# A change to a kernel

A Trainium2 kernel in Tile for eight cores. Each change is traced through the code before it is run; then its result is given, and at the end why.

## The inputs

From the reference program:

~~~python
D_MODEL = 2048
BATCH = 1
SEQ = 256
DEPTH = 2
CTX_LEN = 256
GRID_W = 64
MIX_WIDTH = D_MODEL
F_GROUPS = 4
F_WIDTH = MIX_WIDTH // 4
F_GDIM = F_WIDTH // F_GROUPS
POOL_WINDOWS = (2, 4, 8, 16)
P_GROUPS = len(POOL_WINDOWS)
P_WIDTH = MIX_WIDTH // 4
P_GDIM = P_WIDTH // P_GROUPS
RET_WIDTH = MIX_WIDTH // 2
RET_HEADS = 8
RET_DK = RET_WIDTH // RET_HEADS
RET_CHUNK = 128
N_BRANCH = 3
ROPE_BASE = 10000.0
EPS = 1e-6
F_X_OFF = 0
F_G_OFF = F_X_OFF + F_WIDTH
P_X_OFF = F_G_OFF + F_WIDTH
P_G_OFF = P_X_OFF + P_WIDTH
R_Q_OFF = P_G_OFF + P_WIDTH
R_K_OFF = R_Q_OFF + RET_WIDTH
R_V_OFF = R_K_OFF + RET_WIDTH
R_G_OFF = R_V_OFF + RET_WIDTH
MG_OFF = R_G_OFF + RET_WIDTH
IN_WIDTH = MG_OFF + N_BRANCH * D_MODEL
kernel_name = "hybrid_fourier_pool_retention_dit"
_drawn_inputs = setup_float32
def setup_float32(seed: int = 0) -> dict:
    key = jax.random.key(0)
    ks = jax.random.split(key, 20)
    f32 = jnp.float32
    D = D_MODEL
    def nrm(k, shape, scale):
        return jax.random.normal(k, shape, f32) * scale
    base_decay = (5.0 + jnp.arange(RET_HEADS, dtype=f32)) * math.log(2.0)
    return {
        "x": nrm(ks[0], (BATCH, SEQ, D), 1.0),
        "c": nrm(ks[1], (BATCH, D), 1.0),
        "ctx": nrm(ks[2], (BATCH, CTX_LEN, D), 1.0),
        "c_ctx": nrm(ks[3], (D,), 1.0),
        "w_ada": nrm(ks[4], (DEPTH, D, 3 * D), D ** -0.5),
        "b_ada": nrm(ks[5], (DEPTH, 3 * D), 0.01),
        "norm_g": 1.0 + nrm(ks[6], (DEPTH, D), 0.02),
        "w_in": nrm(ks[7], (DEPTH, D, IN_WIDTH), D ** -0.5),
        "w_fourier": nrm(ks[8], (DEPTH, F_GROUPS, F_GDIM, F_GDIM), F_GDIM ** -0.5),
        "w_pool": nrm(ks[9], (DEPTH, P_GROUPS, P_GDIM, P_GDIM), P_GDIM ** -0.5),
        "pool_scale": 1.0 + nrm(ks[10], (DEPTH, P_WIDTH), 0.02),
        "ret_decay_logit": base_decay[None, None, :] + nrm(ks[11], (DEPTH, 2, RET_HEADS), 0.1),
        "w_up_fourier": nrm(ks[12], (DEPTH, F_WIDTH, D), F_WIDTH ** -0.5),
        "w_up_pool": nrm(ks[13], (DEPTH, P_WIDTH, D), P_WIDTH ** -0.5),
        "w_up_ret": nrm(ks[14], (DEPTH, RET_WIDTH, D), RET_WIDTH ** -0.5),
        "w_out": nrm(ks[15], (DEPTH, D, D), D ** -0.5),
        "final_norm_g": 1.0 + nrm(ks[16], (D,), 0.02),
    }
def setup_float32(seed=0):
    import zlib
    import numpy as np
    out = dict(_drawn_inputs(seed))
    spreads = {}
    factors = {'b_ada': 3.219, 'norm_g': 2.99, 'pool_scale': 7.593, 'final_norm_g': 2.909}
    for name, (base, spread) in spreads.items():
        noise = np.random.default_rng([zlib.crc32(name.encode()), seed]).standard_normal(out[name].shape)
        drawn = base * np.exp(spread * noise) if base else spread * noise
        out[name] = __import__('jax').numpy.asarray(drawn.astype(out[name].dtype))
    for name, factor in factors.items():
        out[name] = (out[name] * factor).astype(out[name].dtype)
    return out
def setup_inputs():
    return {k: jnp.asarray(v).astype(jnp.bfloat16) for k, v in setup_float32(0).items()}
~~~

## The kernel

This version passes the check below. Parts that the changes do not touch are left out, as marked.

~~~python
import math
import ml_dtypes
import numpy as np
from concourse import mybir
import concourse.bass as bass
ALL = ("core_a", "core_b", "hbm")
BF = mybir.dt.bfloat16
F32 = mybir.dt.float32
ACT = mybir.ActivationFunctionType
OP = mybir.AluOpType
AX = mybir.AxisListType
RG = [list(range(8))]
# ... lines 13 to 15 left out
DK = 128
# ... lines 17 to 24 left out
def _constants():
# ... lines 26 to 32 left out
    flag = np.zeros((8, 128, 2), np.float32)
    for r in range(8):
        if r < 4:
            a0, a1 = np.cos(ang_n) / 16, -np.sin(ang_n) / 16
            b_mat[r, :, 0] = np.cos(ang_c) / math.sqrt(128)
            b_mat[r, :, 1] = np.sin(ang_c) / math.sqrt(128)
            flag[r, :, 0] = 1.0
        else:
# ... lines 41 to 45 left out
            flag[r, :, 1] = 1.0
        a = np.concatenate([a0, a1], axis=1)
        a_mat[r] = a.reshape(2, 128, 512).transpose(1, 0, 2)
    cols = np.stack([N - 1 - c, N - 1 - 128 - c, c, 128 + c], axis=1)
    inv = 10000.0 ** (-np.arange(32) / 32.0)
    pos = np.stack([t // 64, t % 64])
    d = np.arange(128)
    ang = pos[d // 64] * inv[d % 32][:, None]
    rot = np.zeros((128, 128))
    for x in range(128):
        if (x % 64) < 32:
            rot[x, x + 32] = -1
        else:
            rot[x, x - 32] = 1
    cf = np.concatenate([cols, np.cos(ang), np.sin(ang)], axis=1)
    cb = np.concatenate([rot.T, np.eye(128), np.ones((128, 128))], axis=1)
    return dict(
        a=a_mat.reshape(8 * 128, 1024).astype(bf),
        b=b_mat.reshape(8 * 128, 384).astype(bf),
        flag=flag.reshape(8 * 128, 2),
        cf=np.ascontiguousarray(cf, np.float32),
        cb=np.ascontiguousarray(cb).astype(bf),
    )
def kernel(tc, ins, outs):
    with (
        tc.sbuf_pool(name="cst", bufs=1) as cp,
        tc.sbuf_pool(name="wk", bufs=1) as wk,
        tc.sbuf_pool(name="wts", bufs=1) as wp,
        tc.psum_pool(name="ps", bufs=1) as pp,
        tc.manual_schedule(engines={mybir.EngineType.PE, mybir.EngineType.SP}),
    ):
        _body(tc, ins, outs, cp, wk, wp, pp)
def _body(tc, ins, outs, cp, wk, wp, pp):
    nc = tc.nc
# ... lines 80 to 88 stand in the diff
    av = [ins["w_ada"][l].rearrange("(k p) c -> p k c", p=128) for l in range(2)]
    def mmt(shape=(128, 512), dt=F32):
        return pp.tile(list(shape), dt, name="mm", tag="mm", bufs=5)
    def aux(shape, dt=F32):
        return pp.tile(list(shape), dt, name="aux", tag="aux", bufs=3)
    def w256(dt=BF, shape=(128, 16, 256), name="w256"):
        return wp.tile(list(shape), dt, name=name, tag="w256", bufs=8)
    def wkt(shape, dt, name, bufs=1):
        return wk.tile(list(shape), dt, name=name, tag=name, bufs=bufs)
    SYNC = mybir.DependencyInfo(mybir.DependencyClass.Sync, mybir.DependencyReason.DATA)
    chain = []
    def ld2(t, src, col, w):
# ... lines 101 to 157 stand in the diff
        ld2(rg, wv[l], pid * 128 + 5120, 128)
        ld2(fg, wv[l], fpo + 512, 128)
    gw, upw, outw = {}, {}, {}
    def load_gate(l, b):
        t = gw[l, b] = w256(name="wgate")
        ld2(t, wv[l], pid * 256 + 6144 + b * 2048, 256)
    def load_up(l):
        t = upw[l] = w256(name="wup")
        ld(t[:, 0:4, :], ins["w_up_fourier"][l].rearrange("(k p) c -> p k c", p=128))
        ld(t[:, 4:8, :], ins["w_up_pool"][l].rearrange("(k p) c -> p k c", p=128))
        ld(t[:, 8:16, :], ins["w_up_ret"][l].rearrange("(k p) c -> p k c", p=128))
    def load_out(l):
        t = outw[l] = w256(name="wout")
# ... lines 171 to 211 stand in the diff
        t = wkt([128, w], F32, f"nt{w}", 2)
        V.tensor_scalar(xx[:], in_, 1.0 / n, EPS, OP.mult, OP.add)
        V.tensor_scalar(out.bitcast(i32), xx[:].bitcast(i32), 1, None, OP.logical_shift_right)
        V.tensor_scalar(out.bitcast(i32), out.bitcast(i32), -1, 0x5F3759DF, OP.mult, OP.add)
        for _ in range(2):
            V.tensor_tensor(t[:], out, out, OP.mult)
            V.scalar_tensor_tensor(t[:], t[:], -0.5, xx[:], OP.mult, OP.mult)
            V.scalar_tensor_tensor(out, t[:], 1.5, out, OP.add, OP.mult)
    def row_of(cols):
        dg = wkt([128, 2, 128], F32, "dg", 2)
        rb = aux([128, 256])
        for tt in range(2):
            V.tensor_scalar(dg[:, tt], idf[:], cols[:, tt : tt + 1], None, OP.mult)
        for tt in range(2):
            PE.matmul(rb[:, tt * 128 : (tt + 1) * 128], lhsT=onef[:], rhs=dg[:, tt], start=True, stop=True)
        return rb
    def ag(dst, src, stream, pat="R p f -> S p R f"):
        with tc.collective(replica_groups=RG, shared_outs=[dst], sems=1, stream=stream) as cc:
            (recv,) = cc.sems
            inc = cc.remote_dma_broadcast_einops(dst, src, remote_sem=recv, repeat=pat)
            cc.wait_inc(recv, inc, acquire=[dst])
    idf = cp.tile([128, 128], F32, name="idf")
    onef = cp.tile([128, 128], F32, name="onef")
    V.memset(onef[:], 1.0)
    V.tensor_copy(idf[:], idb)
    colp = aux([128, 80], BF)
# ... lines 238 to 244 stand in the diff
    nlg = cp.tile([128, 4], F32, name="nlg")
    lsc = cp.tile([128, 1], F32, name="lsc")
    V.memset(lsc[:], -0.5 * math.log(DK))
    V.tensor_scalar(lx[:], lgt[:], -1.0, None, OP.mult)
    V.tensor_tensor(lx[:], lx[:], lgt[:], OP.min)
    S.activation(l1[:], lx[:], ACT.Exp)
    V.tensor_scalar(l1[:], l1[:], 1.0, None, OP.add)
    S.activation(l1[:], l1[:], ACT.Ln)
# ... lines 253 to 314 stand in the diff
            dst = hT[:, k, s * 256 : (s + 1) * 256]
            src = tps[k // 4][:, k % 4]
            shift = modg[:, k // 2, (k % 2) * 2 + s : (k % 2) * 2 + s + 1]
            if k % 2:
                S.activation(dst, src, ACT.Identity, bias=shift, scale=a0[:, k, s : s + 1])
            else:
                V.tensor_scalar(dst, src, a0[:, k, s : s + 1], shift, OP.mult, OP.add)
    mod = [cp.tile([128, 3, 2, 2], F32, name=f"mod{l}") for l in range(2)]
    col = cp.tile([128, 80], F32, name="col")
    def gemv_mm(l, j):
        ps = aux([128, 2, 2])
        for dt in range(2):
            for k in range(16):
                PE.matmul(
                    ps[:, dt, :],
                    lhsT=ada[l, j][:, k, dt * 128 : (dt + 1) * 128],
                    rhs=sc[:, :, k],
                    start=k == 0,
                    stop=k == 15,
# ... lines 334 to 353 stand in the diff
    a0v = a0[:].rearrange("p (r t) v -> p r t v", t=2)
    for v in range(2):
        V.scalar_tensor_tensor(a0v[:, :, :, v], mg[:, :, 1, :, v], 1.0, g0, OP.add, OP.mult)
    modulate(0, tps0)
    def channel_matrices():
        for l in range(2):
            ps = aux([128, 2, 128])
            PE.matmul(ps[:, 0], lhsT=cB[:, 0], rhs=wfp[:, l, 0], start=True, stop=False)
            PE.matmul(ps[:, 0], lhsT=cB[:, 2], rhs=wfp[:, l, 1], start=False, stop=True)
            PE.matmul(ps[:, 1], lhsT=cB[:, 1], rhs=wfp[:, l, 0], start=True, stop=True)
            b = cp.tile([128, 2, 128], BF, name=f"bm{l}")
            V.tensor_copy(b[:], ps[:])
            bmat.append(b)
            p = cp.tile([128, 1], F32, name=f"psc{l}")
            V.tensor_scalar(p[:], col[:, 76 + l : 77 + l], flag[:, 1:2], flag[:, 0:1], OP.mult, OP.add)
            psc.append(p)
    def own_residual():
        for s in range(2):
            tp = aux([128, 2, 256], BF)
            for dt in range(2):
                for tt in range(2):
                    PE.transpose(
                        tp[:, dt, tt * 128 : (tt + 1) * 128], xown[:, s, tt, dt * 128 : (dt + 1) * 128], idb
                    )
            t = cp.tile([128, 2, 256], BF, name=f"xTo{s}")
            V.tensor_copy(t[:], tp[:])
            xTo.append(t)
    def colmm(w, h, n):
        ps = mmt((128, n))
        for k in range(16):
            PE.matmul(ps[:], lhsT=w(k), rhs=h(k), start=k == 0, stop=k == 15)
        return ps
    def rope_a(ps):
        kb = wkt([128, 256], BF, "ropeb", 2)
        S.activation(kb[:], ps, ACT.Copy)
        t1 = wkt([128, 256], F32, "rope1", 2)
        V.tensor_tensor(t1[:], ps, cos, OP.mult)
        return kb, t1
    def rope_b(kb, t1, name):
        rp = aux([128, 256])
        PE.matmul(rp[:], lhsT=rot, rhs=kb[:], start=True, stop=True)
        t2 = wkt([128, 256], F32, "rope2", 1)
        V.tensor_tensor(t2[:], rp[:], sin, OP.mult)
        o = wkt([128, 256], BF, name, 1)
        V.tensor_tensor(o[:], t1[:], t2[:], OP.add)
        return o
    def state_mm(l, ktok, vtok):
        kd = wkt([128, 2, 2, 128], BF, "kd", 1)
        for jt in range(2):
            for d in range(2):
                V.tensor_scalar(kd[:, d, jt], ktok(jt), dcol[l][:, 2 * d + jt : 2 * d + jt + 1], None, OP.mult)
        def rest():
            sp = aux([128, 2, 128])
            for d in range(2):
                for jt in range(2):
                    PE.matmul(sp[:, d], lhsT=kd[:, d, jt], rhs=vtok(jt), start=jt == 0, stop=jt == 1)
            st = wkt([128, 2, 128], BF, "state", 1)
# ... lines 411 to 418 stand in the diff
                sp[:, jt * 256 : (jt + 1) * 256], lhsT=kT[:, jt * 128 : (jt + 1) * 128], rhs=qT[:], start=True, stop=True
            )
        pm = wkt([128, 512], BF, "pm", 1)
        V.tensor_tensor(pm[:], sp[:], dmask[l][:], OP.mult)
        if state is not None:
            qd = wkt([128, 2, 256], BF, "qd", 1)
            for d in range(2):
                V.tensor_tensor(qd[:, d], qT[:], drow[l][:, d], OP.mult)
        ua = aux([128, 512])
        for tt in range(2):
            PE.matmul(ua[:], lhsT=uv[:, tt, 0:128], rhs=cA[:, tt, :], start=tt == 0, stop=tt == 1)
        uab = wkt([128, 512], BF, "uab", 1)
        S.activation(uab[:], ua[:], ACT.Copy)
        yield
        op = aux([128, 256])
        for jt in range(2):
            PE.matmul(
                op[:],
                lhsT=uv[:, jt, 128:256],
                rhs=pm[:, jt * 256 : (jt + 1) * 256],
                start=jt == 0,
                stop=state is None and jt == 1,
            )
        if state is not None:
            for d in range(2):
                PE.matmul(op[:], lhsT=state[:, d], rhs=qd[:, d], start=False, stop=d == 1)
        sq = wkt([128, 256], BF, "sqo", 1)
        S.activation(sq[:], op[:], ACT.Square)
        zf = aux([128, 256])
        for t in range(2):
            PE.matmul(zf[:], lhsT=bmat[l][:, t], rhs=uab[:, t * 256 : (t + 1) * 256], start=t == 0, stop=t == 1)
        yield
        so = aux([128, 2])
        for tt in range(2):
# ... lines 453 to 465 stand in the diff
            for k in range(16):
                PE.matmul(ps[:], lhsT=gw[l, b][:, k, dt * 128 : (dt + 1) * 128], rhs=h(k), start=k == 0, stop=k == 15)
                if k == 7:
                    yield
            S.activation(tg[:, b, dt, :], ps[:], ACT.Tanh, scale=0.5)
            yield
    def run(gen, n=10**6):
        for _ in range(n):
            if next(gen, StopIteration) is StopIteration:
                return
    def up(l, gz, tg, gm, dts, streams):
        for g, dtg in enumerate(dts):
            m = wkt([128, len(dtg), 256], BF, f"m{len(dtg)}", 2)
            for i, dt in enumerate(dtg):
                ps = mmt((128, 2, 256))
                pr = mmt((128, 256))
                for dst, k0, k1 in ((ps[:, 0], 0, 4), (ps[:, 1], 4, 8), (pr[:], 8, 16)):
                    for k in range(k0, k1):
                        rhs = gz[:, k, 0:256] if k < 8 else gz[:, k - 8, 256:512]
                        PE.matmul(
                            dst, lhsT=upw[l][:, k, dt * 128 : (dt + 1) * 128], rhs=rhs, start=k == k0, stop=k == k1 - 1
                        )
                t0 = wkt([128, 256], BF, "mt0", 2)
                t1 = wkt([128, 256], BF, "mt1", 2)
                t2 = wkt([128, 256], BF, "mt2", 2)
                V.scalar_tensor_tensor(t0[:], tg[:, 0, dt], 1.0, ps[:, 0], OP.add, OP.mult)
                V.scalar_tensor_tensor(t1[:], tg[:, 1, dt], 1.0, ps[:, 1], OP.add, OP.mult)
                V.tensor_tensor(t0[:], t0[:], t1[:], OP.add)
                V.scalar_tensor_tensor(t2[:], tg[:, 2, dt], 1.0, pr[:], OP.add, OP.mult)
                V.tensor_tensor(m[:, i], t0[:], t2[:], OP.add)
            ag(gm[g][:], m[:].rearrange("p a b -> p (a b)"), streams[g])
            yield
    gh = [cp.tile([128, 2, 2], F32, name=f"gh{l}") for l in range(2)]
    a1 = cp.tile([128, 2, 2], F32, name="a1")
    def out0(s, gm, x1, ssg, stream):
        ps = mmt((128, 2, 256))
        sq = wkt([128, 2, 256], BF, "qd", 1)
        for dt in range(2):
            for j, k in enumerate(list(range(0, 16, 2)) + list(range(1, 16, 2))):
                PE.matmul(
                    ps[:, dt],
                    lhsT=outw[0][:, k, dt * 128 : (dt + 1) * 128],
# ... lines 508 to 511 left out
        for dt in range(2):
            V.scalar_tensor_tensor(x1[:, dt], ps[:, dt], gh[0][:, dt, s : s + 1], xTo[s][:, dt], OP.mult, OP.add)
            S.activation(sq[:, dt], x1[:, dt], ACT.Square)
        yield
        pss = aux([128, 2])
        for tt in range(2):
            for dt in range(2):
                PE.matmul(
                    pss[:, tt : tt + 1],
                    lhsT=sq[:, dt, tt * 128 : (tt + 1) * 128],
                    rhs=oneb[:, 0:1],
                    start=dt == 0,
                    stop=dt == 1,
                )
        ssp = wkt([128, 2], F32, f"ssp{s}", 1)
        V.tensor_copy(ssp[:], pss[:])
        ag(ssg[:], ssp[:], stream)
    def norm1(s, ssg, x1, gx, stream):
        rr = wkt([128, 2], F32, "rrn", 2)
        V.tensor_reduce(rr[:], ssg[:].rearrange("p r t -> p t r"), AX.X, OP.add)
        rq = wkt([128, 2], F32, "rrm", 2)
        rsqrt(rq[:], rr[:], D)
        yield
        rb = row_of(rq)
        pay = wkt([128, 2, 256], BF, f"pay{s}", 1)
        t = wkt([128, 2, 256], F32, "hn", 1)
        for dt in range(2):
            V.scalar_tensor_tensor(t[:, dt], x1[:, dt], a1[:, dt, s : s + 1], rb[:], OP.mult, OP.mult)
            V.tensor_scalar(pay[:, dt], t[:, dt], mod[1][:, 0, dt, s : s + 1], None, OP.add)
        ag(gx[:], pay[:].rearrange("p a b -> p (a b)"), stream)
    def gbuf(tag, w=512):
        return cp.tile([128, 8, w], BF, name=tag, tag=tag, bufs=1)
    gz = [gbuf("gB"), gbuf("gA")]
    gmx = gbuf("gC")
    gmc = [gbuf(f"gm1{d}", 256) for d in range(2)]
    x1 = [cp.tile([128, 2, 256], F32, name=f"x1{s}") for s in range(2)]
    tg = [cp.tile([128, 3, 2, 256], BF, name=f"tg{s}") for s in range(2)]
# ... lines 549 to 558 stand in the diff
    S.activation(kTc[:], kps[:, 0:256], ACT.Copy)
    rk = rope_a(kps[:, 256:512])
    qps = colmm(lambda k: wq[:, k, :], hj, 512)
    qTc = wkt([128, 256], BF, "qT0")
    S.activation(qTc[:], qps[:, 0:256], ACT.Copy)
    rq_ = rope_a(qps[:, 256:512])
    kTx = rope_b(*rk, "kT1")
    uv = wkt([128, 4, 256], BF, "uv")
    def uvmm(t, lhs, w, dst, eng):
        ps = mmt((128, 256))
        for k in range(16):
            PE.matmul(ps[:], lhsT=lhs(k), rhs=w(k), start=k == 0, stop=k == 15)
        if eng:
            V.tensor_copy(dst, ps[:])
        else:
            S.activation(dst, ps[:], ACT.Copy)
    for t in range(4):
        uvmm(
            t,
            lambda k: hT[:, k, t * 128 : (t + 1) * 128],
            lambda k: uvk[:, k, 0:256],
            uv[:, t],
            t % 2,
        )
        if t == 0:
            qTx = rope_b(*rq_, "qT1")
        if t == 1:
            ktp = aux([128, 2, 128], BF)
            for jt in range(2):
                PE.transpose(ktp[:, jt], kTc[:, jt * 128 : (jt + 1) * 128], idb)
            st0 = state_mm(0, lambda jt: ktp[:, jt], lambda jt: uv[:, jt, 128:256])
        if t == 2:
            channel_matrices()
    ps = colmm(lambda k: wrg[:, k, :], hj, 512)
    srg = wkt([128, 512], BF, "srg")
# ... lines 594 to 601 stand in the diff
    ORD = [(b, dt) for b in range(3) for dt in range(2)]
    gx_f = gates(0, lambda k: hT[:, k, 256:512], tg[1], ORD)
    gc_f = gates(0, lambda k: hT[:, k, 0:256], tg[0], ORD)
    next(mx)
    run(gx_f, 1)
    next(mx)
    run(gx_f, 2)
    run(mx)
    next(mc)
    run(gx_f, 1)
    next(mc)
    run(gx_f, 1)
    next(mc)
    run(gx_f, 2)
    run(mc)
    run(gx_f)
    own_residual()
    run(up(0, gz[1], tg[1], [gmx], [(0, 1)], "d"))
    run(gc_f, 2)
    gemv_out(0, 2, gemv_mm(0, 2))
    V.tensor_scalar(gh[0][:], mod[0][:, 2], 0.5, None, OP.mult)
    run(gc_f, 4)
    gemv_out(1, 1, gemv_mm(1, 1))
    gemv_out(1, 2, gemv_mm(1, 2))
    V.tensor_scalar(gh[1][:], mod[1][:, 2], 0.5, None, OP.mult)
    for dt in range(2):
        V.tensor_scalar(a1[:, dt], mod[1][:, 1, dt], 1.0, col[:, 78 + dt : 79 + dt], OP.add, OP.mult)
    ox = out0(1, lambda k: gmx[:, k // 2, (k % 2) * 256 : (k % 2) * 256 + 256], x1[1], ssg[1], "b")
    next(ox)
    run(gc_f, 1)
    run(ox)
    gemv_out(1, 0, gemv_mm(1, 0))
    run(gc_f, 3)
    gxb = gbuf("gA")
    nx = norm1(1, ssg[1], x1[1], gxb, "a")
    next(nx)
    run(gc_f, 1)
    run(nx)
    run(gc_f)
    run(up(0, gz[0], tg[0], gmc, [(0,), (1,)], "cd"))
    uvk, wq, wrg, wfg = p1w[1]
    hx = lambda k: gxb[:, k // 2, (k % 2) * 256 : (k % 2) * 256 + 256]
    kps = colmm(lambda k: uvk[:, k, 256:384], hx, 256)
    rk = rope_a(kps[:])
    qps = colmm(lambda k: wq[:, k, :], hx, 256)
    rq_ = rope_a(qps[:])
    kTx = rope_b(*rk, "kT1")
    uv = wkt([128, 4, 256], BF, "uv")
    for t in range(2):
        uvmm(t, lambda k: hx(k)[:, t * 128 : (t + 1) * 128], lambda k: uvk[:, k, 0:256], uv[:, t], 0)
        if t == 0:
            qTx = rope_b(*rq_, "qT1")
    oc = out0(0, lambda k: gmc[k % 2][:, k // 2, :], x1[0], ssg[0], "b")
    next(oc)
    ps = colmm(lambda k: wrg[:, k, :], hx, 256)
    srg = wkt([128, 512], BF, "srg")
    S.activation(srg[:, 0:256], ps[:], ACT.Silu)
    run(oc)
    ps = colmm(lambda k: wfg[:, k, :], hx, 256)
    sfg = wkt([128, 512], BF, "sfg")
    S.activation(sfg[:, 0:256], ps[:], ACT.Silu)
    ORD1 = [(b, dt) for dt in range(2) for b in range(3)]
    g1 = gates(1, hx, tg[1], ORD1)
    run(g1, 2)
    gcb = gbuf("gB")
    nx = norm1(0, ssg[0], x1[0], gcb, "c")
    next(nx)
    run(g1, 1)
    run(nx)
    run(g1, 3)
    gr = wkt([128, 256], F32, "grow")
    rb = row_of(gh[1][:, :, 1])
    V.tensor_copy(gr[:], rb[:])
    x1t = wk.tile([128, 2, 256], F32, name="x1t", tag="x1t", bufs=1)
    for tt in range(2):
        tp = aux([128, 256])
        for dt in range(2):
            PE.transpose(tp[:, dt * 128 : (dt + 1) * 128], x1[1][:, dt, tt * 128 : (tt + 1) * 128], idf[:])
        V.tensor_copy(x1t[:, tt], tp[:])
    hc = lambda k: gcb[:, k // 2, (k % 2) * 256 : (k % 2) * 256 + 256]
    for t in range(2):
        uvmm(t, lambda k: hc(k)[:, t * 128 : (t + 1) * 128], lambda k: uvk[:, k, 128:384], uv[:, 2 + t], 0)
# ... lines 684 to 691 stand in the diff
    run(g1, 1)
    next(mx)
# ... lines 694 to 727 stand in the diff
~~~

## The check

Each version is built for the chip and then run in the instruction-level simulator with its race detector on. The run must end, and the outputs must be finite and agree with the reference within bounds. A version can fail by a data race, a semaphore race, a deadlock, NaN or inf, wrong values, a read of memory that it has not written, or a refusal by the build. The simulator fills memory that was never written with NaN and refuses most reads of bytes that still belong to an earlier tile. Tile gives a tile its slot at its first write; tiles of one tag take their slots in the order in which the code first writes them, while other ready work may be reordered; a deadlock over slots is found when the kernel is built.

## Change 1, to the kernel above

~~~diff
--- before.py
+++ after.py
@@ -80,9 +80,6 @@
     V, S, PE, SP, G = nc.vector, nc.scalar, nc.tensor, nc.sync, nc.gpsimd
     K = _constants()
     cten = {n: nc.inline_tensor(a, name="cst" + n) for n, a in K.items()}
-    pid = SP.partition_id()
-    pid4 = pid % 4
-    fpo = pid * 128 + (pid // 4) * 512
     i32 = mybir.dt.int32
     x_in, ctx_in = ins["x"], ins["ctx"]
     wv = [ins["w_in"][l].rearrange("(k p) c -> p k c", p=128) for l in range(2)]
@@ -101,57 +98,52 @@
         for h in range(2):
             ks = slice(h * 8, h * 8 + 8)
             ld(t[:, ks], src[:, ks, bass.ds(col, w)])
-    def ld(out, in_, depth=2):
+    def ld(out, in_, depth=2, after=None):
         i = SP.dma_start(out=out, in_=in_)
         if len(chain) >= depth:
             tc.add_manual_dep(i.ins, chain[-depth].ins.name, SYNC, reason="bounded DMA queue")
+        if after is not None:
+            tc.add_manual_dep(i.ins, after.ins.name, SYNC, reason="the gather goes first")
         chain.append(i)
         return i
     cb = cp.tile([128, 384], BF, name="cb")
     rot, idb, oneb = cb[:, 0:128], cb[:, 128:256], cb[:, 256:384]
     stage = cp.tile([80, 128], BF, name="stage")
     raw = [w256(shape=(128, 2, 2048), name="raw") for _ in range(2)]
+    for tt in range(2):
+        ld(raw[0][:, tt, :], ctx_in[0, tt * 128 : (tt + 1) * 128, :])
+    pid = SP.partition_id()
+    pid4 = pid % 4
+    fpo = pid * 128 + (pid // 4) * 512
     lgt = cp.tile([128, 4], BF, name="lgt")
+    cf = cp.tile([128, 516], F32, name="cf")
+    ccol, cos, sin = cf[:, 0:4], cf[:, 4:260], cf[:, 260:516]
     S.dma_start(out=stage[0:16, :], in_=ins["c"][0].rearrange("(k p) -> k p", p=128))
     S.dma_start(out=stage[16:32, :], in_=ins["c_ctx"].rearrange("(k p) -> k p", p=128))
     S.dma_start(out=cb[:], in_=cten["cb"][:, :])
     S.dma_start(out=lgt[:], in_=ins["ret_decay_logit"].rearrange("l d h -> (l d h)").partition_broadcast(128))
-    S.dma_start(out=stage[32:64, :], in_=ins["norm_g"].rearrange("l (k p) -> (l k) p", p=128))
-    cf = cp.tile([128, 516], F32, name="cf")
-    ccol, cos, sin = cf[:, 0:4], cf[:, 4:260], cf[:, 260:516]
-    S.dma_start(out=cf[:, 0:4], in_=cten["cf"][:, 0:4])
-    for tt in range(2):
-        ld(raw[0][:, tt, :], ctx_in[0, tt * 128 : (tt + 1) * 128, :])
     ada = {}
-    def load_ada(l, j):
+    def load_ada(l, j, depth=2):
         t = ada[l, j] = w256(name="ada")
         for h in range(2):
-            ld(t[:, h * 8 : h * 8 + 8], av[l][:, h * 8 : h * 8 + 8, bass.ds(pid * 256 + j * 2048, 256)])
-    load_ada(0, 1)
-    load_ada(0, 0)
-    for l in range(2):
-        for j in range(3):
-            SP.dma_start(
-                out=stage[64 + l * 6 + j * 2 : 66 + l * 6 + j * 2, :],
-                in_=ins["b_ada"][l, bass.ds(pid * 256 + j * 2048, 256)].rearrange("(k p) -> k p", p=128),
-            )
-    for l in range(2):
-        SP.dma_start(
-            out=stage[76 + l : 77 + l, :],
-            in_=ins["pool_scale"][l, bass.ds(pid4 * 128, 128)].rearrange("(k p) -> k p", p=128),
-        )
+            ld(t[:, h * 8 : h * 8 + 8], av[l][:, h * 8 : h * 8 + 8, bass.ds(pid * 256 + j * 2048, 256)], depth)
+    load_ada(0, 1, 3)
+    bav = ins["b_ada"].rearrange("l (j c) -> (l j) c", j=3)
+    for k in range(2):
+        SP.dma_start(out=stage[64 + k * 6 : 70 + k * 6, :], in_=bav[:, bass.ds(pid * 256 + k * 128, 128)])
+    load_ada(0, 0, 3)
+    for tt in range(2):
+        ld(raw[1][:, tt, :], x_in[0, tt * 128 : (tt + 1) * 128, :], 3)
+    SP.dma_start(out=stage[76:78, :], in_=ins["pool_scale"][:, bass.ds(pid4 * 128, 128)])
     SP.dma_start(out=stage[78:80, :], in_=ins["norm_g"][1, bass.ds(pid * 256, 256)].rearrange("(k p) -> k p", p=128))
-    for tt in range(2):
-        ld(raw[1][:, tt, :], x_in[0, tt * 128 : (tt + 1) * 128, :])
     p1w = [None, None]
-    def load_p1(l):
+    def load_p1(l, after=None):
         uvk = wp.tile([128, 16, 384], BF, name="uvk", tag="uvk", bufs=1)
         q, rg, fg = (wp.tile([128, 16, 128], BF, name=n, tag="w128", bufs=4) for n in ("wq", "wrg", "wfg"))
         p1w[l] = uvk, q, rg, fg
         for h in range(2):
             ks = slice(h * 8, h * 8 + 8)
-            ld(uvk[:, ks, 256:384], wv[l][:, ks, bass.ds(pid * 128 + 3072, 128)])
-        yield
+            ld(uvk[:, ks, 256:384], wv[l][:, ks, bass.ds(pid * 128 + 3072, 128)], 2 if l else 4, after)
         ld2(q, wv[l], pid * 128 + 2048, 128)
         ld2(uvk[:, :, 128:256], wv[l], pid * 128 + 4096, 128)
         ld2(uvk[:, :, 0:128], wv[l], fpo, 128)
@@ -171,41 +163,6 @@
         src = ins["w_out"][l].rearrange("(k p) c -> p k c", p=128)
         for h in range(2):
             ld(t[:, h * 8 : h * 8 + 8], src[:, h * 8 : h * 8 + 8])
-    lp = load_p1(0)
-    next(lp)
-    for _ in lp:
-        pass
-    SP.dma_start(out=cf[:, 4:516], in_=cten["cf"][:, 4:516])
-    cA = cp.tile([128, 2, 512], BF, name="cA")
-    cB = cp.tile([128, 3, 128], BF, name="cB")
-    flag = cp.tile([128, 2], F32, name="flag")
-    SP.dma_start(out=cA[:].rearrange("p a b -> p (a b)"), in_=cten["a"][bass.ds(pid * 128, 128), :])
-    SP.dma_start(out=cB[:].rearrange("p a b -> p (a b)"), in_=cten["b"][bass.ds(pid * 128, 128), :])
-    SP.dma_start(out=flag[:], in_=cten["flag"][bass.ds(pid * 128, 128), :])
-    wfp = cp.tile([128, 2, 2, 128], BF, name="wfp")
-    for l in range(2):
-        for n, w in enumerate(("w_fourier", "w_pool")):
-            SP.dma_start(out=wfp[:, l, n], in_=ins[w][l, bass.ds(pid4, 1)].rearrange("a p c -> p (a c)"))
-    for b in range(3):
-        load_gate(0, b)
-    load_up(0)
-    xown = wkt([128, 2, 2, 256], BF, "x1t")
-    for s, src in enumerate((ctx_in, x_in)):
-        ld(xown[:, s], src[0, :, bass.ds(pid * 256, 256)].rearrange("(t p) c -> p t c", p=128))
-    load_ada(0, 2)
-    load_ada(1, 1)
-    load_ada(1, 2)
-    load_out(0)
-    load_ada(1, 0)
-    lp = load_p1(1)
-    for _ in lp:
-        pass
-    fgrow = cp.tile([128, 256], BF, name="fgrow")
-    SP.dma_start(out=fgrow[:], in_=ins["final_norm_g"][bass.ds(pid * 256, 256)].partition_broadcast(128))
-    for b in range(3):
-        load_gate(1, b)
-    load_up(1)
-    load_out(1)
     def rsqrt(out, in_, n):
         w = out.shape[-1]
         xx = wkt([128, w], F32, f"nx{w}", 2)
@@ -238,7 +195,19 @@
     PE.transpose(colp[:, 0:32], stage[0:32, :], idb[0:32, 0:32])
     sc = cp.tile([128, 2, 16], BF, name="sc")
     S.activation(sc[:].rearrange("p a b -> p (a b)"), colp[:, 0:32], ACT.Silu)
+    S.dma_start(out=cf[:, 0:4], in_=cten["cf"][:, 0:4])
+    S.dma_start(out=stage[32:64, :], in_=ins["norm_g"].rearrange("l (k p) -> (l k) p", p=128))
     dmask, drow, dcol, bmat, psc, xTo = [], [], [], [], [], []
+    scr = cp.tile([128, 4, 512], F32, name="scr", tag="gC", bufs=1)
+    scd = cp.tile([128, 2, 2, 256], i32, name="scd", tag="gB", bufs=1)
+    G.iota(scd[:, 0], [[-128, 2], [1, 256]], base=0, channel_multiplier=-1)
+    G.iota(scd[:, 1, 0], [[1, 256]], base=1, channel_multiplier=0)
+    G.iota(scd[:, 1, 1], [[-1, 256]], base=256, channel_multiplier=0)
+    dif, crow, du, dw = (scr[:, i] for i in range(4))
+    G.tensor_copy(dif, scd[:, 0].rearrange("p a b -> p (a b)"))
+    G.tensor_scalar(du, dif, 0.0, None, OP.max)
+    G.tensor_scalar(dw, dif, 0.0, None, OP.min)
+    G.tensor_copy(crow, scd[:, 1].rearrange("p a b -> p (a b)"))
     lx = cp.tile([128, 4], F32, name="lx")
     l1 = cp.tile([128, 4], F32, name="l1")
     lg = cp.tile([128, 4], F32, name="lg")
@@ -253,62 +222,40 @@
     V.tensor_scalar(lg[:], lgt[:], 0.0, None, OP.min)
     V.tensor_tensor(lg[:], lg[:], l1[:], OP.subtract)
     V.tensor_scalar(nlg[:], lg[:], -1.0, None, OP.mult)
-    scr = cp.tile([128, 4, 512], F32, name="scr", tag="gC", bufs=1)
-    scd = cp.tile([128, 2, 2, 256], i32, name="scd", tag="gB", bufs=1)
-    G.iota(scd[:, 0], [[-128, 2], [1, 256]], base=0, channel_multiplier=-1)
-    G.iota(scd[:, 1, 0], [[1, 256]], base=1, channel_multiplier=0)
-    G.iota(scd[:, 1, 1], [[-1, 256]], base=256, channel_multiplier=0)
-    dif, crow, du, dw = (scr[:, i] for i in range(4))
-    G.tensor_copy(dif, scd[:, 0].rearrange("p a b -> p (a b)"))
-    G.tensor_scalar(du, dif, 0.0, None, OP.max)
-    G.tensor_scalar(dw, dif, 0.0, None, OP.min)
-    G.tensor_copy(crow, scd[:, 1].rearrange("p a b -> p (a b)"))
-    for l in range(2):
-        m = cp.tile([128, 512], F32, name=f"dm{l}")
-        V.tensor_scalar(m[:], du, lg[:, 2 * l : 2 * l + 1], None, OP.mult)
-        V.scalar_tensor_tensor(m[:], dw, nlg[:, 2 * l + 1 : 2 * l + 2], m[:], OP.mult, OP.add)
-        S.activation(m[:], m[:], ACT.Exp, bias=lsc[:, 0:1])
-        for jt in range(2):
-            dg_ = m[:, jt * 384 : jt * 384 + 128]
-            V.scalar_tensor_tensor(dg_, idf[:], DK**-0.5, dg_, OP.mult, OP.add)
-        dmask.append(m)
-        r = cp.tile([128, 2, 256], F32, name=f"dr{l}")
-        w = cp.tile([128, 4], F32, name=f"dc{l}")
-        for d in range(2):
-            g1_ = lg[:, 2 * l + d : 2 * l + d + 1]
-            S.activation(r[:, d], crow[:, d * 256 : d * 256 + 256], ACT.Exp, scale=g1_, bias=lsc[:, 0:1])
-            S.activation(w[:, 2 * d : 2 * d + 2], ccol[:, 2 * d : 2 * d + 2], ACT.Exp, scale=g1_)
-        drow.append(r)
-        dcol.append(w)
     hT = cp.tile([128, 16, 512], BF, name="hT")
     ssq = cp.tile([128, 4], F32, name="ssq")
     rsx = cp.tile([128, 4], F32, name="rsx")
-    def prep(s):
+    sqh = cp.tile([128, 4, 2], F32, name="sqh")
+    def squares(s):
         for tt in range(2):
             t = s * 2 + tt
-            junk = hT[:, t * 4 : t * 4 + 4, :].rearrange("p a b -> p (a b)")
-            src = raw[s][:, tt, :]
-            if s and tt:
-                S.activation(junk, src, ACT.Square, accum_out=ssq[:, t : t + 1])
-            else:
-                V.tensor_tensor_reduce(junk, src, src, 1.0, 0.0, OP.mult, OP.add, ssq[:, t : t + 1])
+            for h in range(2):
+                if h and not s:
+                    continue
+                cs = slice(h * 1024, (h + 1) * 1024) if s else slice(0, 2048)
+                w = cs.stop - cs.start
+                junk = hT[:, t * 4 : t * 4 + 4, :].rearrange("p a b -> p (a b)")[:, cs]
+                src = raw[s][:, tt, cs]
+                if h:
+                    S.activation(junk, src, ACT.Square, accum_out=sqh[:, t, h : h + 1])
+                else:
+                    V.tensor_tensor_reduce(
+                        junk, src, src, 1.0, 0.0, OP.mult, OP.add, sqh[:, t, 0:1] if s else ssq[:, t : t + 1]
+                    )
+    def normal(s):
+        if s:
+            V.tensor_tensor(ssq[:, 2:4], sqh[:, 2:4, 0], sqh[:, 2:4, 1], OP.add)
         rsqrt(rsx[:, 2 * s : 2 * s + 2], ssq[:, 2 * s : 2 * s + 2], D)
         for tt in range(2):
             t = s * 2 + tt
-            src = raw[s][:, tt, :]
-            if s and tt:
-                S.activation(src, src, ACT.Copy, scale=rsx[:, t : t + 1])
-            else:
-                V.tensor_scalar(src, src, rsx[:, t : t + 1], None, OP.mult)
-    def transposes(s):
-        tps = []
+            V.tensor_scalar(raw[s][:, tt, :], raw[s][:, tt, :], rsx[:, t : t + 1], None, OP.mult)
+    def transposes(s, tps):
         for k4 in range(4):
-            tp = mmt((128, 4, 256), BF)
+            tp = tps[k4]
             for kk in range(4):
                 for tt in range(2):
                     k = k4 * 4 + kk
                     PE.transpose(tp[:, kk, tt * 128 : (tt + 1) * 128], raw[s][:, tt, k * 128 : (k + 1) * 128], idb)
-            tps.append(tp)
         return tps
     def modulate(s, tps):
         for k in range(16):
@@ -334,20 +281,73 @@
                 )
         return ps
     def gemv_out(l, j, ps):
-        c0 = 64 + l * 6 + j * 2
+        c0 = 64 + l * 3 + j
         for s in range(2):
-            V.tensor_tensor(mod[l][:, j, :, s], ps[:, :, 1 - s], col[:, c0 : c0 + 2], OP.add)
-    prep(0)
+            w = V.tensor_tensor(mod[l][:, j, :, s], ps[:, :, 1 - s], col[:, c0 : c0 + 7 : 6], OP.add)
+        return w
+    squares(0)
+    def tables():
+        for l in range(2):
+            m = cp.tile([128, 512], F32, name=f"dm{l}")
+            V.tensor_scalar(m[:], du, lg[:, 2 * l : 2 * l + 1], None, OP.mult)
+            V.scalar_tensor_tensor(m[:], dw, nlg[:, 2 * l + 1 : 2 * l + 2], m[:], OP.mult, OP.add)
+            S.activation(m[:], m[:], ACT.Exp, bias=lsc[:, 0:1])
+            for jt in range(2):
+                dg_ = m[:, jt * 384 : jt * 384 + 128]
+                V.scalar_tensor_tensor(dg_, idf[:], DK**-0.5, dg_, OP.mult, OP.add)
+            dmask.append(m)
+            r = cp.tile([128, 2, 256], F32, name=f"dr{l}")
+            w = cp.tile([128, 4], F32, name=f"dc{l}")
+            for d in range(2):
+                g1_ = lg[:, 2 * l + d : 2 * l + d + 1]
+                S.activation(r[:, d], crow[:, d * 256 : d * 256 + 256], ACT.Exp, scale=g1_, bias=lsc[:, 0:1])
+                S.activation(w[:, 2 * d : 2 * d + 2], ccol[:, 2 * d : 2 * d + 2], ACT.Exp, scale=g1_)
+            drow.append(r)
+            dcol.append(w)
+    tables()
+    normal(0)
     ps1 = gemv_mm(0, 1)
+    ps0 = gemv_mm(0, 0)
     colp2 = aux([128, 80], BF)
     PE.transpose(colp2[:, :], stage[:, :], idb[0:80, 0:80])
     V.tensor_copy(col[:], colp2[:])
     gemv_out(0, 1, ps1)
-    tps0 = transposes(0)
-    gemv_out(0, 0, gemv_mm(0, 0))
+    modw = gemv_out(0, 0, ps0)
+    tps0 = transposes(0, [mmt((128, 4, 256), BF) for _ in range(4)])
     modg = cp.tile([128, 8, 8], F32, name="modg")
     ag(modg[:], mod[0][:, 0:2].rearrange("p a b c -> p (a b c)"), "a")
-    prep(1)
+    load_p1(0, modw)
+    SP.dma_start(out=cf[:, 4:516], in_=cten["cf"][:, 4:516])
+    cA = cp.tile([128, 2, 512], BF, name="cA")
+    cB = cp.tile([128, 3, 128], BF, name="cB")
+    flag = cp.tile([128, 2], F32, name="flag")
+    SP.dma_start(out=cA[:].rearrange("p a b -> p (a b)"), in_=cten["a"][bass.ds(pid * 128, 128), :])
+    SP.dma_start(out=cB[:].rearrange("p a b -> p (a b)"), in_=cten["b"][bass.ds(pid * 128, 128), :])
+    SP.dma_start(out=flag[:], in_=cten["flag"][bass.ds(pid * 128, 128), :])
+    wfp = cp.tile([128, 2, 2, 128], BF, name="wfp")
+    for l in range(2):
+        for n, w in enumerate(("w_fourier", "w_pool")):
+            SP.dma_start(out=wfp[:, l, n], in_=ins[w][l, bass.ds(pid4, 1)].rearrange("a p c -> p (a c)"))
+    for b in range(3):
+        load_gate(0, b)
+    load_up(0)
+    xown = wkt([128, 2, 2, 256], BF, "x1t")
+    for s, src in enumerate((ctx_in, x_in)):
+        ld(xown[:, s], src[0, :, bass.ds(pid * 256, 256)].rearrange("(t p) c -> p t c", p=128))
+    load_ada(0, 2)
+    load_ada(1, 1)
+    load_ada(1, 2)
+    load_out(0)
+    load_ada(1, 0)
+    load_p1(1)
+    fgrow = cp.tile([128, 256], BF, name="fgrow")
+    SP.dma_start(out=fgrow[:], in_=ins["final_norm_g"][bass.ds(pid * 256, 256)].partition_broadcast(128))
+    for b in range(3):
+        load_gate(1, b)
+    load_up(1)
+    load_out(1)
+    squares(1)
+    normal(1)
     a0 = cp.tile([128, 16, 2], F32, name="a0")
     mg = modg[:].rearrange("p r (j t v) -> p r j t v", j=2, t=2)
     g0 = col[:, 32:48].rearrange("p (r t) -> p r t", t=2)
@@ -411,8 +411,8 @@
             S.activation(st[:], sp[:], ACT.Copy)
             return st
         return rest
-    def mixers(l, s, kT, qT, uv, srg, sfg, state, gz, stream):
-        z = wkt([128, 2, 256], BF, f"z{s}", 1)
+    def mixers(l, s, kT, qT, uv, srg, sfg, state, gz, streams):
+        z = wkt([128, len(gz), 2, 256 // len(gz)], BF, f"z{s}", 1)
         sp = aux([128, 512])
         for jt in range(2):
             PE.matmul(
@@ -453,13 +453,16 @@
             PE.matmul(so[:, tt : tt + 1], lhsT=sq[:, tt * 128 : (tt + 1) * 128], rhs=oneb[:, 0:1], start=True, stop=True)
         rr = wkt([128, 2], F32, "rrm", 2)
         rsqrt(rr[:], so[:], DK)
-        V.scalar_tensor_tensor(z[:, 0], zf[:], psc[l][:, 0:1], sfg, OP.mult, OP.mult)
+        halves = lambda ap: ap.rearrange("p (h n) -> p h n", h=len(gz))
+        V.scalar_tensor_tensor(z[:, :, 0], halves(zf[:]), psc[l][:, 0:1], halves(sfg), OP.mult, OP.mult)
         osr = wkt([128, 256], F32, "osr", 1)
         V.tensor_tensor(osr[:], op[:], srg, OP.mult)
         yield
         rb = row_of(rr)
-        V.tensor_tensor(z[:, 1], rb[:], osr[:], OP.mult)
-        ag(gz[:], z[:].rearrange("p a b -> p (a b)"), stream)
+        n = 256 // len(gz)
+        for i, g in enumerate(gz):
+            V.tensor_tensor(z[:, i, 1], rb[:, i * n : i * n + n], osr[:, i * n : i * n + n], OP.mult)
+            ag(g[:], z[:, i].rearrange("p a b -> p (a b)"), streams[i])
     def gates(l, h, tg, order):
         for b, dt in order:
             ps = mmt((128, 256))
@@ -549,10 +552,11 @@
     ssg = [cp.tile([128, 8, 2], F32, name=f"ssg{s}") for s in range(2)]
     uvk, wq, wrg, wfg = p1w[0]
     hj = lambda k: hT[:, k, :]
-    kps = aux([128, 512])
+    tps1 = [mmt((128, 4, 256), BF)] + [aux((128, 4, 256), BF) for _ in range(3)]
+    kps = mmt((128, 512))
     for k in range(16):
         PE.matmul(kps[:, 0:256], lhsT=uvk[:, k, 256:384], rhs=hT[:, k, 0:256], start=k == 0, stop=k == 15)
-    modulate(1, transposes(1))
+    modulate(1, transposes(1, tps1))
     for k in range(16):
         PE.matmul(kps[:, 256:512], lhsT=uvk[:, k, 256:384], rhs=hT[:, k, 256:512], start=k == 0, stop=k == 15)
     kTc = wkt([128, 256], BF, "kT0")
@@ -594,8 +598,8 @@
     S.activation(srg[:], ps[:], ACT.Silu)
     state = st0()
     sfg = wkt([128, 512], BF, "sfg")
-    mx = mixers(0, 1, kTx, qTx, uv[:, 2:4], srg[:, 256:512], sfg[:, 256:512], state, gz[1], "b")
-    mc = mixers(0, 0, kTc, qTc, uv[:, 0:2], srg[:, 0:256], sfg[:, 0:256], None, gz[0], "c")
+    mx = mixers(0, 1, kTx, qTx, uv[:, 2:4], srg[:, 256:512], sfg[:, 256:512], state, [gz[1]], "b")
+    mc = mixers(0, 0, kTc, qTc, uv[:, 0:2], srg[:, 0:256], sfg[:, 0:256], None, [gz[0]], "c")
     next(mx)
     ps = colmm(lambda k: wfg[:, k, :], hj, 512)
     S.activation(sfg[:], ps[:], ACT.Silu)
@@ -684,8 +688,8 @@
     st1 = state_mm(1, lambda jt: uv[:, 2 + jt, 128:256], lambda jt: uv[:, 2 + jt, 0:128])
     run(g1, 1)
     state = st1()
-    gzb = gbuf("gC")
-    mx = mixers(1, 1, kTx, qTx, uv[:, 0:2], srg[:, 0:256], sfg[:, 0:256], state, gzb, "b")
+    gzb = [gbuf(f"gm1{d}", 256) for d in range(2)]
+    mx = mixers(1, 1, kTx, qTx, uv[:, 0:2], srg[:, 0:256], sfg[:, 0:256], state, gzb, "bc")
     next(mx)
     run(g1, 1)
     next(mx)
@@ -694,34 +698,59 @@
     run(g1, 2)
     run(mx)
     run(g1)
-    gmb = [gbuf(f"gm1{d}", 256) for d in range(2)]
-    u1 = up(1, gzb, tg[1], gmb, [(0,), (1,)], "cd")
-    run(u1)
-    pso = [mmt((128, 256)) for _ in range(2)]
-    for d in range(2):
-        for tt in range(2):
-            for r in range(8):
-                PE.matmul(
-                    pso[tt][:],
-                    lhsT=gmb[d][:, r, tt * 128 : (tt + 1) * 128],
-                    rhs=outw[1][:, 2 * r + d, :],
-                    start=d == 0 and r == 0,
-                    stop=d == 1 and r == 7,
-                )
-    for tt in range(2):
+    scn = cp.tile([128, 2, 8, 256], BF, name="gmb", tag="gC", bufs=1)
+    gmb = [scn[:, d] for d in range(2)]
+    def up1(tt):
+        ts = slice(tt * 128, (tt + 1) * 128)
+        m = wkt([128, 2, 128], BF, "m1", 2)
+        for dt in range(2):
+            ps = mmt((128, 3, 128))
+            for b, k0, k1 in ((0, 0, 4), (1, 4, 8), (2, 8, 16)):
+                for k in range(k0, k1):
+                    PE.matmul(
+                        ps[:, b],
+                        lhsT=upw[1][:, k, dt * 128 : (dt + 1) * 128],
+                        rhs=gzb[tt][:, k % 8, (k // 8) * 128 : (k // 8) * 128 + 128],
+                        start=k == k0,
+                        stop=k == k1 - 1,
+                    )
+            t3 = wkt([128, 3, 128], BF, "mt3", 2)
+            V.scalar_tensor_tensor(t3[:], tg[1][:, :, dt, ts], 1.0, ps[:], OP.add, OP.mult)
+            V.tensor_tensor(t3[:, 0], t3[:, 0], t3[:, 1], OP.add)
+            V.tensor_tensor(m[:, dt], t3[:, 0], t3[:, 2], OP.add)
+        ag(gmb[tt], m[:].rearrange("p a b -> p (a b)"), "da"[tt])
+    def out1(tt):
+        pso = mmt((128, 256))
+        for k in range(16):
+            PE.matmul(
+                pso[:],
+                lhsT=gmb[tt][:, k // 2, (k % 2) * 128 : (k % 2) * 128 + 128],
+                rhs=outw[1][:, k, :],
+                start=k == 0,
+                stop=k == 15,
+            )
         x2 = wkt([128, 256], F32, "rope1", 2)
-        V.tensor_tensor(x2[:], pso[tt][:], gr[:], OP.mult)
+        V.tensor_tensor(x2[:], pso[:], gr[:], OP.mult)
         V.tensor_tensor(x2[:], x2[:], x1t[:, tt], OP.add)
         pay = wkt([128, 258], BF, "payf", 2)
         junk = wkt([128, 256], BF, "sqo", 1)
         S.activation(junk[:], x2[:], ACT.Square, accum_out=pay[:, 256:258].bitcast(F32))
         V.tensor_tensor(pay[:, 0:256], x2[:], fgrow[:], OP.mult)
         gf = wp.tile([128, 8, 258], BF, name="gf", tag="w256", bufs=8)
-        ag(gf[:].bitcast(F32), pay[:].bitcast(F32), "ab"[tt])
+        ag(gf[:].bitcast(F32), pay[:].bitcast(F32), "bc"[tt])
+        return gf
+    def store(tt, gf):
         rr = wkt([128, 1], F32, "rrf", 2)
         rq = wkt([128, 1], F32, "rqf", 2)
         V.tensor_reduce(rr[:], gf[:, :, 256:258].bitcast(F32).rearrange("p r t -> p t r"), AX.X, OP.add)
         rsqrt(rq[:], rr[:], D)
         ob = wp.tile([128, 8, 256], BF, name="ob", tag="w128", bufs=4)
-        V.tensor_scalar(ob[:], gf[:, :, 0:256], rq[:, 0:1], None, OP.mult)
+        V.tensor_scalar(ob[:, 0:5], gf[:, 0:5, 0:256], rq[:, 0:1], None, OP.mult)
+        S.activation(ob[:, 5:8], gf[:, 5:8, 0:256], ACT.Copy, scale=rq[:, 0:1])
         SP.dma_start(out=outs[0][0, tt * 128 : (tt + 1) * 128, :], in_=ob[:].rearrange("p a b -> p (a b)"))
+    up1(0)
+    up1(1)
+    gf0 = out1(0)
+    gf1 = out1(1)
+    store(0, gf0)
+    store(1, gf1)
~~~

### Trace

1. Inventory, in diff order.
   - `pid` moves behind the two `raw[0]` loads.
   - `ld` gains `after`, and `load_ada` gains `depth`. The `b_ada` and `pool_scale` loads are merged into rows 64 to 77 of `stage`. `raw[1]` is loaded after both `ada` tiles.
   - `load_p1` loses its `yield`. The later weight loads move behind the `modg` gather.
   - `scr`/`scd` (tags gC, gB) are filled earlier, and `tables()` wraps the decay tables.
   - `prep` splits into `squares`/`normal` with a new `sqh`, and `gemv_out` uses a stride-6 column slice.
   - `mixers` takes lists of `gz` and streams.
   - `tps1` uses one mm and three aux banks, and `kps` moves to mm.
   - Layer 1: `gzb` moves to tags gm10/gm11 and `scn` to gC. `up1`, `out1` and `store` replace the old tail, with a new tag `mt3`.

2. Names. `pid`, `pid4` and `fpo` are first used by `load_ada(0, 1, 3)` and later loads, all behind their new definitions. `load_p1` had exactly one `yield`. Without it, the plain calls `load_p1(0, modw)` and `load_p1(1)` execute the body, and `p1w[0]` is set before `uvk, wq, wrg, wfg = p1w[0]`.

3. Bias rows. `bav` is [6, 2048], row l*3+j. Load k writes `stage[64 + k * 6 : 70 + k * 6]`, so (l, j, k) sits at 64+6k+3l+j. `gemv_out` reads `col[:, c0 : c0 + 7 : 6]`, giving c0 and c0+6: for (0,0) 64 and 70, for (0,1) 65 and 71, for (1,2) 69 and 75. These match. `pool_scale` fills rows 76 and 77, and `norm_g` rows 78 and 79. All 80 rows have a writer before the `colp2` transpose.

4. Does the `after` edge close a cycle? SP keeps code order. The `uvk` load waits for `modw`, which needs `ps0` and `col`. These need `ada[0,0]`, `ada[0,1]`, `stage` and `sc`. The SP loads among them (raw[0], ada, `bav`, raw[1], pool_scale, norm_g) stand ahead of `uvk` and depend only on older chain entries. The ACT DMAs for `stage` and `cb` need nothing from SP. PE runs gemv(0,1), gemv(0,0), colp2, transposes(0), none needing `uvk`. The edge points backwards everywhere. For the chain, `ada` h0 sees length 2 < 3 and gets no edge; h1 sees 3 and names raw[0] tt0.

5. Slots of w256 (8). First writes: raw0, ada01, ada00, raw1, three gates, up0. `ada(0,2)`, `ada(1,1)`, `ada(1,2)` and `out0` reuse raw0, the two old ada slots and raw1. raw1 is released by `transposes(1)`, whose PE predecessor needs the already loaded `uvk` and hT from `modulate(0)`. `ada(1,0)` waits for gemv_mm(0,2), which does not need it. gate1 tiles follow the last use of gate(0,0) in `gc_f`, gemv(1,1) and gemv(1,2). up1 and out1 follow gemv(1,0) and the last use of gate(0,1) in `gc_f`. Both `gf` tiles come last, with layer-0 slots free. No cycle.

6. PSUM slots. aux: `colp`, `ps1`, `ps0`, then `colp2` as the fourth. It takes `colp`'s bank, freed by the Silu that both gemvs need anyway. mm: `tps0` holds four banks and `kps` takes the fifth. The tile() call of `tps1[0]` precedes that of `kps`, but `kps` is written first. The first `kps` matmuls need hT from `modulate(0)`, so the `tps0` banks drain before `tps1[0]` is written. The three aux banks are free after `gemv_out` and the `col` copy. Each tile is 4*256*2 = 2048 B, one bank.

7. Does the second half of `kps` spoil the first? The PSUM page of the Trainium skill says a first matmul clears bits over the bank, not data. The first 256 columns are complete by then, so their values survive.

8. Squares. For s=0 only h=0 runs, over 2048 columns into `ssq`. For s=1, t=2 and 3, VectorE writes `sqh[:, t, 0]` over columns 0 to 1023 and ACT `sqh[:, t, 1]` over 1024 to 2047. `normal(1)` adds both before `rsqrt`. The junk halves are disjoint in hT rows 8 to 15 and precede `modulate(0)` in code. `ssq[:, 2:4]` is thereby written before its read.

9. Decay tables. `scr` and `scd` are filled on GpSimd from SBUF only. `tables()` reads `scr`, `lg`, `nlg`, `lsc`, `idf` and `ccol`, the last from the ACT DMA of `cf[:, 0:4]`. SP writes `cf[:, 4:516]`, disjoint bytes.

10. Layer 0 `mixers`: z is [128, 1, 2, 256], payload 512, as before. Layer 1: z is [128, 2, 2, 128], 1024 B under the same tag. `z[:, :, 0]` and `halves(zf[:])` are both [128, 2, 128]. Gather i carries 256 columns into `gzb[i]` [128, 8, 256]. `scalar_tensor_tensor` has one PSUM tensor input, within the rule.

11. `up1`: k=0 reads rank 0 columns 0:128; k=7 rank 7; k=8 rank 0 columns 128:256; k=15 rank 7. Fourier and pool use ranks 0 to 3 and 4 to 7, and retention all eight, matching the weight rows. `ps` is 3*128*4 = 1536 B with three closed groups in turn. `tg[1][:, :, dt, ts]` is [128, 3, 128]; `run(g1)` has filled it.

12. `out1`: payload column dt*128+c of rank r meets `outw[1][:, 2r+dt]`; k//2 and k%2 give exactly that. Tokens tt*128 onward match `x1t[:, tt]`.

13. Could a peer write gm10/gm11 or gC too early? A peer's z needs `gcb`, hence every core's `out0(0)` statistics, made after its `gmc` matmuls. A peer's m needs all z, after every `gmx` read. The two gathers into `scn` touch disjoint halves. The causal chain through the gathers orders them, in addition to `shared_outs`.

14. Space, padded to 32 B. cst 80704 and wts 65536+12288+16384 = 94208. wk is 36992, including 1536 for `mt3`. The sum is 211904 against about 212,800, leaving about 900 B on the visible tiles. It fits, narrowly. The Trainium skill gives the usable size as approximate, so a residue of doubt remains.

15. Tail. `store` writes ob blocks 0:5 on VectorE and 5:8 on ACT; the output DMA reads all eight. `payf` has two slots and the two `gf` tiles take two of w256's eight, so splitting `out1` from `store` overwrites nothing.

16. Forecast: no fault followed from a step. The riskiest new access is the pair of gathers into halves of `scn`, closed by `gmb = [scn[:, d] for d in range(2)]` together with step 13. Tight SBUF space is the next risk. A pass is expected.

Verdict before the run: it passes the check (chance of passing: 80 in 100).

### Result

The version passed the check.

## Why change 1 passed

A near version read memory that it had not written, or went out of bounds:

~~~text
concourse.bass_interp.WorkerFailure: Worker process crashed during simulation: 1 (exit code 1), 2 (exit code 1), 3 (exit code 1), 4 (exit code 1), 5 (exit code 1), 6 (exit code 1), 7 (exit code 1), 8 (exit code 1)
Worker 1 raised ValueError: stage_109: access pattern [[256, 6], [1, 256]] at element offset 8192, with 2-byte elements, spans bytes [0, 512) of each partition, counted from the tensor's first byte there, but the tensor's bytes there are [0, 256). On trn2 a run past the end does not wrap into the next partition: it lands on whatever is allocated after the tensor in the same one. Keep the access inside the tensor, or allocate one tensor that covers the whole range
[cut]
~~~

From that version to this one:

~~~diff
--- before.py
+++ after.py
@@ -129,10 +129,7 @@
             ld(t[:, h * 8 : h * 8 + 8], av[l][:, h * 8 : h * 8 + 8, bass.ds(pid * 256 + j * 2048, 256)], depth)
     load_ada(0, 1, 3)
-    SP.dma_start(
-        out=stage[64:76, :].rearrange("(m k) p -> m k p", k=2),
-        in_=ins["b_ada"].rearrange("l (j c) -> (l j) c", j=3)[:, bass.ds(pid * 256, 256)].rearrange(
-            "m (k p) -> m k p", p=128
-        ),
-    )
+    bav = ins["b_ada"].rearrange("l (j c) -> (l j) c", j=3)
+    for k in range(2):
+        SP.dma_start(out=stage[64 + k * 6 : 70 + k * 6, :], in_=bav[:, bass.ds(pid * 256 + k * 128, 128)])
     load_ada(0, 0, 3)
     for tt in range(2):
@@ -285,7 +282,7 @@
         return ps
     def gemv_out(l, j, ps):
-        c0 = 64 + l * 6 + j * 2
+        c0 = 64 + l * 3 + j
         for s in range(2):
-            w = V.tensor_tensor(mod[l][:, j, :, s], ps[:, :, 1 - s], col[:, c0 : c0 + 2], OP.add)
+            w = V.tensor_tensor(mod[l][:, j, :, s], ps[:, :, 1 - s], col[:, c0 : c0 + 7 : 6], OP.add)
         return w
     squares(0)
~~~

The easiest place to break was the merged load of `b_ada` into `stage`. Each of its rows is one partition of 128 bf16 values, 256 bytes. The near version wrote one DMA through `stage[64:76, :].rearrange("(m k) p -> m k p", k=2)`. That pattern keeps m as dim 0, stepping two rows, and makes k a later dim stepping one whole row. The message shows the result: `[[256, 6], [1, 256]]` spans bytes [0, 512) of each partition while the tensor holds [0, 256).

The deciding rule stands in the message and in the Trainium skill's DMA page: partitions come from dim 0 alone, and a run past the row's end does not wrap into the next partition.

This version keeps rows whole: `out=stage[64 + k * 6 : 70 + k * 6, :]`, two DMAs of six partitions by 128 elements. The layout thereby turns from 64+6l+2j+k into 64+6k+3l+j, and the reader follows it: `c0 = 64 + l * 3 + j` with `col[:, c0 : c0 + 7 : 6]`, that is c0 and c0+6. For l=1, j=2 these are 69 and 75, the last row of each of the two loads. Had only the write changed, the biases would likely have come out permuted (not run).

On a chip. No chip run of this version is shown, and a pass in the simulator leaves that open.

The trace in hindsight. Step 3 decided it: it recounted the bias rows and matched `c0`, `c0+6` to the new layout. It did not say that each destination stays inside its partition's 256 bytes, the point on which the near version failed.

Step 16 named the two gathers into `scn` as riskiest; the run with a fault was in the `stage` load instead.

Step 14's space doubt is settled: the build found room. Recounted over the printed tiles, its 80704, 94208 and 36992 B and their sum of 211904 B hold. Step 13's ordering argument met no race in the checker.

To carry over. When small DMAs are merged into one, check that the SBUF side steps partitions in dim 0 only and stays within the tensor's bytes per partition; if the row layout changes to allow that, recompute every reader's indices.
